# A change to a kernel

A Trainium2 kernel in raw Bass. Each change is traced through the code before it is run; then its result is given, and at the end why.

## The inputs

From the reference program:

~~~python
D_MODEL = 1024
BATCH = 1
SEQ = 512
DEPTH = 1
CHUNK = 64
CONV_CH = D_MODEL
CONV_WIDTH = 31
SG_WIDTH = D_MODEL
SG_HEADS = 8
SG_HEAD_DIM = SG_WIDTH // SG_HEADS
SG_BLOCK = 128
N_GROUPS = 4
EXPERTS_PER_GROUP = 8
N_EXPERTS = N_GROUPS * EXPERTS_PER_GROUP
TOP_K = 2
D_EXPERT = D_MODEL // 2
EXPERT_BLOCK = 256
IN_COLS = 2 * CONV_CH + 2 * SG_WIDTH + 2 * D_MODEL
EPS = 1e-6
N_HEADS_A = 8
HEAD_DIM_A = 64
N_IDX_HEADS = 16
IDX_DIM = 64
TOPK_MAX = 256
N_HEADS_B = 8
QK_NOPE_DIM = 64
QK_ROPE_DIM = 32
V_DIM_B = 64
Q_LORA = 384
KV_LORA = 256
D_MIX = N_HEADS_A * HEAD_DIM_A + N_HEADS_B * V_DIM_B
D_FF = 2816
ROPE_THETA = 10000.0
Q_BLOCK = 128
PROJ_SIZES = (
    N_HEADS_A * HEAD_DIM_A,
    HEAD_DIM_A,
    HEAD_DIM_A,
    N_IDX_HEADS * IDX_DIM,
    IDX_DIM,
    N_IDX_HEADS,
    Q_LORA,
    KV_LORA,
    QK_ROPE_DIM,
)
D_PROJ = sum(PROJ_SIZES)
_drawn_inputs = setup_inputs
def setup_inputs(seed=0):
    out = dict(first_inputs(seed))
    for name, value in second_inputs(seed + 1).items():
        if name != "x":
            out[name + "_2"] = value
    return out
def setup_inputs(seed=0):
    import zlib
    import numpy as np
    out = dict(_drawn_inputs(seed))
    spreads = {}
    factors = {'conv_ln_g': 2.897,
     'sg_ln_g': 3.708,
     'sg_ln_b': 3.307,
     'b_sg': 4.55,
     'b_router_group': 3.818,
     'b_router_expert': 4.312,
     'g_q_lat_2': 5.801,
     'g_kv_lat_2': 3.269,
     'g_ffn2_2': 3.158}
    for name, (base, spread) in spreads.items():
        noise = np.random.default_rng([zlib.crc32(name.encode()), seed]).standard_normal(out[name].shape)
        drawn = base * np.exp(spread * noise) if base else spread * noise
        out[name] = __import__('jax').numpy.asarray(drawn.astype(out[name].dtype))
    for name, factor in factors.items():
        out[name] = (out[name] * factor).astype(out[name].dtype)
    return out
~~~

## The kernel

This version passes the check below. Parts that the changes do not touch are left out, as marked.

~~~python
from contextlib import ExitStack
import numpy as np
import concourse.bass as bass
from concourse import mybir
P = 128
T = 512
TT = T // P
D = 1024
KT = D // P
EPS = 1e-6
CONV_W = 31
PAD = CONV_W - 1
# ... lines 13 to 16 left out
GROUPS, PER_GROUP = 4, 8
EXPERTS = GROUPS * PER_GROUP
D_EXP = 512
TOP = 2
CAP, CAP_BITS = 64, 6
PASSES = (TOP * T) // CAP + EXPERTS
# ... lines 23 to 25 left out
BIG = 1.0e5
# ... lines 27 to 31 left out
NOPE, ROPE, VB = 64, 32, 64
# ... lines 33 to 60 left out
K_HALF = 1220
K_CA = 1224
K_SA, K_CBT, K_SB = K_CA + T, K_CA + 2 * T, K_CA + 3 * T
K_N = K_CA + 4 * T
def constants():
# ... lines 66 to 70 left out
    def rotation(starts, half):
        m = np.zeros((P, P), np.float32)
        for s in starts:
            for j in range(half):
                m[s + half + j, s + j] = -1
                m[s + j, s + half + j] = 1
# ... lines 77 to 82 left out
    c[:, K_HALF] = p // CAP
# ... lines 84 to 93 left out
def program(nc, A, out):
    with ExitStack() as ctx:
# ... lines 96 to 99 left out
        const = sb("const", K_N)
# ... lines 101 to 118 left out
        ident, ones = const[:, K_ID:K_ID + P], const[:, K_ONE:K_ONE + P]
# ... lines 120 to 142 left out
        NR = GROUPS + EXPERTS
# ... lines 144 to 146 left out
        gather_row = sb("gather_row", PASSES + 4, I32)
        scatter_row = sb("scatter_row", PASSES + 4, I32)
        row_weight = sb("row_weight", PASSES + 4)
        S_TURN, S_SLOT, S_END = 0, PASSES + 1, 2 * PASSES + 2
        sched = sb("schedule", 2 * PASSES + 2 + EXPERTS, I32)
# ... lines 152 to 154 left out
        e_int = sb("expert_of_pass", 2 * PASSES, I32)
# ... lines 156 to 210 left out
        psum = ctx.enter_context(nc.psum_tensor("psum", [P, 8, T], F32))
# ... lines 212 to 262 left out
        dchain = sem("dve_step")
# ... lines 264 to 406 left out
        def x1_ready(eng, half, t):
            if t < TT - 1:
                eng.wait_ge(x1_r, (TT - 1) * half + t + 1)
            else:
                group_read(eng, G_WO + half)
# ... lines 412 to 418 left out
        def sp_block1(sp):
            sp.dma_start(const[:, 0:K_UP], A["consts"][:, 0:K_UP]).then_inc(consts_in, 16)
# ... lines 421 to 438 left out
            sp.dma_start(const[:, K_UP:K_N], A["consts"][:, K_UP:K_N]).then_inc(tables_in, 16)
# ... lines 440 to 896 left out
        def residual_rows(dve, half):
            dve.wait_ge(xb_out, 32)
            for t in range(TT):
                if t < TT - 1:
                    dve.wait_ge(row_done, (TT - 1) * half + t + 1)
                else:
                    dve.wait_ge(w_used, C_WO + 4 * half + 4)
                rows = x1_tok[:, t, half * HALF:half * HALF + HALF]
                ins = dve.tensor_tensor(rows, bank(G_WO + half, t), rows, ALU.add)
                ins.then_inc(x1_r if t < TT - 1 else evac[(G_WO + half) % 2], 1)
        moe = {n: sem("moe_" + n) for n in (
            "h_tok", "h_dram", "scale", "exp_in", "exp", "onehot", "rank", "pos", "table",
            "tables", "x_t", "x", "gu", "act", "prod", "h_t", "h", "y", "pass", "done", "begun", "sum_t", "sums", "drained", "pair")}
        gathered = [sem(f"moe_gathered{b}") for b in range(2)]
        scattered = [sem(f"moe_scattered{b}") for b in range(2)]
        w_gu = [sem(f"moe_gate_up_in{b}") for b in range(WSLOTS)]
        w_dn = [sem(f"moe_down_in{b}") for b in range(WSLOTS)]
        y_in = [sem(f"expert_rows_in{t}") for t in range(TT)]
        idx_r = sem("moe_index_ready")
        wr_in = sem("router_in")
        h_dram = nc.dram_tensor("normed_rows", (2 * T, HALF), F32, kind="Internal").ap()
        y_dram = nc.dram_tensor("expert_rows", (2 * TOP * T, HALF), F32, kind="Internal").ap()
        SC = [0]
        def scratch(*dims):
            n = int(np.prod(dims))
            o = SC[0]
            SC[0] += n
            assert SC[0] <= 2560
            t = raw_[:, o:o + n]
            if len(dims) == 2:
                t = t.rearrange("p (a b) -> p a b", b=dims[1])
            if len(dims) == 3:
                t = t.rearrange("p (a b c) -> p a b c", b=dims[1], c=dims[2])
            return t
        lg = scratch(TT, NR)
        g_max, g_sel, g_w, v1, v2, i1, i2, den = (scratch(TT, 1) for _ in range(8))
        token_scale = scratch(TT, 1)
        g_tmp, g_hot = scratch(TT, GROUPS), scratch(TT, GROUPS)
        e_all = scratch(TT, GROUPS, PER_GROUP)
        es, e_tmp, e_hot = scratch(TT, PER_GROUP), scratch(TT, PER_GROUP), scratch(TT, PER_GROUP)
        ex = scratch(TT, GROUPS + 1)
        hot = [scratch(TT, EXPERTS) for _ in range(TOP)]
        hots, place = scratch(TT, EXPERTS), scratch(TT, EXPERTS)
        w_tok = [scratch(TT, 1) for _ in range(TOP)]
        pos_f = scratch(TT, TOP)
        n_tok, n_pass, p_end, p_base = (scratch(EXPERTS) for _ in range(4))
        ids = scratch(EXPERTS)
        NA, NPS = TT * TOP, PASSES + 4
        slot_f, pass_f, choice = scratch(TT, TOP), scratch(TT, TOP), scratch(TT, TOP)
        held = scratch(NA, 2, NPS)
        slot_hot = sq_[:, :].rearrange("p (a s) -> p a s", s=P)
        pass_hot = stat_mean[:, 0:NA * NPS].rearrange("p (a n) -> p a n", n=NPS)
        over = scratch(EXPERTS, T // CAP)
        e_of = scratch(PASSES)
        late = raw_[:, 2560:2560 + PASSES * EXPERTS].rearrange("p (n e) -> p n e", e=EXPERTS)
        pos = pos_i[:, :].rearrange("p (t j) -> p t j", j=TOP)
        def iota(n):
            return const[:, K_IOTA:K_IOTA + n]
        def expert_rows(name, e, k):
            src = A[name].rearrange("o e (h p k) n -> (o e) p h k n", p=P, k=k)
            return src[e] if isinstance(e, int) else src[bass.ds(e, 1)].rearrange("o p h k n -> p (o h) k n")
        def load_gate_up(sp, e, b):
            for w, name in enumerate(("w_expert_gate", "w_expert_up")):
                sp.dma_start(wgu[b][:, w, :, :].rearrange("p (h k) n -> p h k n", h=2),
                             expert_rows(name, e, KT // 2)).then_inc(w_gu[b], 16)
        def load_down(sp, e, b):
            sp.dma_start(wd[b].rearrange("p (h k) n -> p h k n", h=2), expert_rows("w_expert_down", e, 2)).then_inc(
                w_dn[b], 16)
        def sp_router(sp):
            wv = A["w_router_group"].rearrange("o (k p) e -> p (o k) e", p=P)
            we = A["w_router_expert"].rearrange("o (k p) e -> p (o k) e", p=P)
            with nc.allow_non_contiguous_dma(reason="router weights"):
                sp.dma_start(wr[:, :, 0:GROUPS], wv).then_inc(wr_in, 16)
                sp.dma_start(wr[:, :, GROUPS:NR], we).then_inc(wr_in, 16)
                sp.dma_start(br[:, 0:GROUPS], A["b_router_group"].to_broadcast([P, GROUPS])).then_inc(wr_in, 16)
                sp.dma_start(br[:, GROUPS:NR], A["b_router_expert"].to_broadcast([P, EXPERTS])).then_inc(wr_in, 16)
        def sp_moe(sp):
            sp.wait_ge(w_used, C_WO)
            load_gate_up(sp, 0, 0)
            load_down(sp, 0, 0)
            sp.wait_ge(lo_r, 4 * KT)
            load_gate_up(sp, 1, 1)
            load_down(sp, 1, 1)
            sp.wait_ge(w_used, C_WO + 8)
            load_down(sp, 2, 2)
            for t in range(TT):
                sp.wait_ge(moe["h_tok"], t + 1)
                sp.dma_start(h_dram[2 * P * t:2 * P * (t + 1), :].rearrange("(p h) d -> p (h d)", h=2),
# ... lines 985 to 991 stand in the diff
                load_gate_up(sp, e, b)
                sp.wait_ge(moe["pass"], end + 1)
                load_down(sp, e, b)
            with sp.Fori(1, EXPERTS // WSLOTS) as i:
                for b in range(WSLOTS):
                    reload(i * WSLOTS + b, b, sched[0:1, bass.ds(S_END + WSLOTS * i - WSLOTS + b, 1)])
            for e in range(EXPERTS // WSLOTS * WSLOTS, EXPERTS):
                reload(e, e % WSLOTS, sched[0:1, S_END + e - WSLOTS:S_END + e - WSLOTS + 1])
            sp.wait_ge(moe["done"], 1)
            sp.wait_ge(moe["drained"], 1)
            for t in range(TT):
                sp.dma_start(y_tok[:, t, :, :].rearrange("p j d -> p (j d)"),
                             y_dram[2 * TOP * P * t:2 * TOP * P * (t + 1), :].rearrange(
                                 "(p r) d -> p (r d)", r=2 * TOP)).then_inc(y_in[t], 16)
        def logits_part(pe, k):
            if k < 4:
                pe.wait_ge(xt_a, k + 1)
            elif k % 2 == 0:
                pe.wait_ge(xt_a, 3 + k // 2)
            else:
                pe.wait_ge(xt_d, (k - 3) // 2)
            if k == 0:
                pe.wait_ge(gain_r, 1)
            for t in range(TT):
                mm = pe.matmul(psum[:, 0, t * 64:t * 64 + NR], xt_part[k % 4][:, t * P:(t + 1) * P], wr[:, k, :],
                               start=(k == 0 and t == 0), stop=(k == KT - 1 and t == TT - 1))
            mm.then_inc(lg_u, 1)
        def pe_moe(pe):
            pe.wait_ge(xt_a, 4)
            for t in range(TT):
                x1_ready(pe, 1, t)
                for k in range(4, KT):
                    mm = pe.transpose(psum[:, k - 3, t * P:(t + 1) * P], x1_tok[:, t, k * P:(k + 1) * P], ident)
                    if t == TT - 1:
                        mm.then_inc(rows_t, 1)
            for k in range(4, KT):
                logits_part(pe, k)
            pe.wait_ge(moe["onehot"], 1)
            every = hots.rearrange("p t e -> p (t e)")
            pe.matmul(psum[:, 1, 0:P], const[:, K_UP:K_UP + P], every, start=True, stop=False)
            for t in range(1, TT):
                n = (TT - t) * EXPERTS
                pe.matmul(psum[:, 1, P - n:P], ones, every[:, 0:n], start=False, stop=False)
            mm = pe.matmul(psum[:, 1, P:2 * P], ones, every, start=False, stop=True)
            mm.then_inc(moe["rank"], 1)
            pe.wait_ge(moe["pos"], 1)
            for a in range(NA):
                mm = pe.matmul(psum[:, 1, 256:256 + 2 * NPS], slot_hot[:, a, :], held[:, a, :, :].rearrange(
                    "p f n -> p (f n)"), start=(a == 0), stop=(a == NA - 1))
            mm.then_inc(moe["table"], 1)
            def turn(n, b):
                pe.wait_ge(gathered[b], 16 * (n // 2 + 1) if isinstance(n, int) else n * 8 + (16 - 8 * b))
                if not isinstance(n, int) or n >= 2:
                    pe.wait_ge(moe["x"], n - 1)
                for c in range(4):
                    mm = pe.transpose(psum[:, b, c * P:(c + 1) * P], xg[b].rearrange("p (i c) -> p c i", c=4)[:, c, :], ident)
                mm.then_inc(moe["x_t"], 1)
            def gate_up(n, b, w, halfway):
                for k in range(KT):
                    if k == KT // 2 and halfway is not None:
                        halfway()
                    for q in range(2):
                        mm = pe.matmul(psum[q * CAP:(q + 1) * CAP, 2 + b, :].rearrange("p (w n) -> p w n", w=2),
                                       xgT[b][:, k % 4, (k // 4) * CAP:(k // 4 + 1) * CAP],
                                       wgu[w][:, :, k, q * 256:(q + 1) * 256], start=(k == 0), stop=(k == KT - 1))
                mm.then_inc(moe["gu"], 1)
            def down(n, b, w):
                for k in range(4):
                    for q in range(2):
                        mm = pe.matmul(psum[q * CAP:(q + 1) * CAP, 6 + b, :],
                                       heT[b][:, k % 2, (k // 2) * CAP:(k // 2 + 1) * CAP],
                                       wd[w][:, k, q * T:(q + 1) * T], start=(k == 0), stop=(k == 3))
                mm.then_inc(moe["pass"], 1)
            def turns_of(n):
                return pe.value_load(sched[0:1, n:n + 1] if isinstance(n, int) else sched[0:1, bass.ds(S_TURN + n, 1)],
                                     min_val=0, max_val=EXPERTS // WSLOTS)
            def slot_of(n):
                return pe.value_load(sched[0:1, S_SLOT + n:S_SLOT + n + 1] if isinstance(n, int)
                                     else sched[0:1, bass.ds(S_SLOT + n, 1)], min_val=0, max_val=WSLOTS - 1)
            def first_half(n, b, halfway):
                turns, slot = turns_of(n), slot_of(n)
                def gate_up_of(w):
                    pe.wait_ge(w_gu[w], turns * 32 + 32)
                    gate_up(n, b, w, halfway)
                pe.wait_ge(moe["x"], n + 1)
                with pe.If(slot < 1):
                    gate_up_of(0)
                with pe.Else():
                    with pe.If(slot < 2):
                        gate_up_of(1)
                    with pe.Else():
                        gate_up_of(2)
            def turn_h(n, b):
                pe.wait_ge(moe["prod"], n + 1)
                for c in range(2):
                    mm = pe.transpose(psum[:, 4 + b, c * P:(c + 1) * P],
                                      h_sg[b].rearrange("p (i c) -> p c i", c=2)[:, c, :], ident)
                mm.then_inc(moe["h_t"], 1)
            def second_half(n, b):
                turns, slot = turns_of(n), slot_of(n)
                def down_of(w):
                    pe.wait_ge(w_dn[w], turns * 16 + 16)
                    down(n, b, w)
                pe.wait_ge(moe["h"], n + 1)
                if not isinstance(n, int) or n >= 2:
                    pe.wait_ge(moe["y"], n - 1)
                with pe.If(slot < 1):
                    down_of(0)
                with pe.Else():
                    with pe.If(slot < 2):
                        down_of(1)
                    with pe.Else():
                        down_of(2)
            def two(i):
                for b in range(2):
                    n = 2 * i + b
# ... lines 1108 to 1117 stand in the diff
            total = pe.value_load(sched[0:1, S_END + EXPERTS - 1:S_END + EXPERTS], min_val=1, max_val=PASSES)
            with pe.Fori(1, PASSES // 2) as i:
                with pe.If(i * 2 < total):
                    two(i)
            for t in range(TT):
                pe.wait_ge(moe["sums"], t + 1)
                for k in range(KT):
                    mm = pe.transpose(psum[:, k, t * P:(t + 1) * P], y_sum[:, t, k * P:(k + 1) * P], ident)
                    if t == TT - 1:
                        mm.then_inc(moe["sum_t"], 1)
        def act_moe(act):
            for t in range(TT):
                x1_ready(act, 1, t)
                act.wait_ge(rsq_r, 4 * TT + t)
                act.activation(junk[:, :], x1_tok[:, t, HALF:D], ACT.Square, accum_out=stat(R_B, t)).then_inc(rsq_r, 1)
            for k in (4, 6):
                act.wait_ge(rows_t, 3 * KT + k + 1)
                act.wait_ge(lg_u, k - 3)
                act.activation(xt_part[k % 4], psum[:, k - 3, :], ACT.Copy).then_inc(xt_a, 1)
            act.wait_ge(mean_r, 3)
            act.activation(stat(R_SUM), stat(R_SUM), ACT.Sqrt, bias=eps_col, scale=1.0 / D).then_inc(rroot_r, 1)
            act.wait_ge(moe["scale"], 1)
            for t in range(TT):
                act.activation(h_tok[:, t, :], x1_tok[:, t, :], ACT.Identity, scale=token_scale[:, t, :]).then_inc(
                    moe["h_tok"], 1)
            act.wait_ge(moe["exp_in"], 2)
            act.activation(ex, ex, ACT.Exp).then_inc(moe["exp"], 1)
            def pass2(n, b):
                act.wait_ge(moe["gu"], n + 2)
                if not isinstance(n, int) or n >= 2:
                    act.wait_ge(moe["h_t"], n - 1)
                act.activation(h_sg[b], psum[:, 2 + b, 0:256], ACT.Silu).then_inc(moe["act"], 1)
            def two(i):
# ... lines 1151 to 1157 stand in the diff
                with act.If(i * 2 < total):
                    two(i)
        def dve_moe(dve):
            dve.wait_ge(tables_in, 48)
            dve.tensor_tensor(both_gains, gain_of("norm_final_g"), gain_of("g_ffn1_2"), ALU.mult).then_inc(gain_r, 1)
            dve.wait_ge(w_lo, C_WO + 8)
            for j in range(TOP):
                dve.tensor_scalar(choice[:, :, j:j + 1], const[:, K_TOK:K_TOK + TT].unsqueeze(2), float(TOP), j - BIG,
                                  ALU.mult, ALU.add)
            dve.tensor_scalar(over, iota(T // CAP).unsqueeze(1).to_broadcast([P, EXPERTS, T // CAP]), float(CAP), None,
                              ALU.mult)
            dve.tensor_scalar(ids, iota(EXPERTS), -AWAY * (PER_GROUP + 1.0), None, ALU.add)
            residual_rows(dve, 1)
            for k in (5, 7):
                dve.wait_ge(rows_t, 3 * KT + k + 1)
                dve.wait_ge(lg_u, k - 3)
                dve.tensor_copy(xt_part[k % 4], psum[:, k - 3, :]).then_inc(xt_d, 1)
            dve.wait_ge(rsq_r, 5 * TT)
            dve.tensor_tensor(stat(R_SUM), stat(R_A), stat(R_B), ALU.add).then_inc(mean_r, 1)
            dve.wait_ge(rroot_r, TT + 3)
            dve.reciprocal(token_scale.rearrange("p t o -> p (t o)"), stat(R_SUM)).then_inc(moe["scale"], 1)
            dve.wait_ge(lg_u, KT)
            def bc(t, n):
                return t.to_broadcast([P, TT, n])
            def counts(n):
                return iota(n).unsqueeze(1).to_broadcast([P, TT, n])
            def link(ins):
                dlink(dve, ins)
            def first_max(vals, n, best, where, one_hot, tmp):
                link(dve.tensor_reduce(best, vals, AX.X, ALU.max))
                link(dve.tensor_tensor(tmp, vals, bc(best, n), ALU.is_equal))
                link(dve.scalar_tensor_tensor(out=tmp, in0=tmp, scalar=-AWAY, in1=counts(n), op0=ALU.mult, op1=ALU.add))
                link(dve.tensor_reduce(where, tmp, AX.X, ALU.min))
                link(dve.tensor_tensor(one_hot, tmp, bc(where, n), ALU.is_equal))
            lg_ps = psum[:, 0, 0:TT * 64].rearrange("p (t e) -> p t e", e=64)[:, :, 0:NR]
            dve.wait_ge(moe["scale"], 1)
            link(dve.tensor_tensor(lg, lg_ps, bc(token_scale, NR), ALU.mult))
            link(dve.tensor_tensor(lg, lg, br.unsqueeze(1).to_broadcast([P, TT, NR]), ALU.add))
            gl = lg[:, :, 0:GROUPS]
            first_max(gl, GROUPS, g_max, g_sel, g_hot, g_tmp)
            link(dve.tensor_tensor(e_all, lg[:, :, GROUPS:NR].rearrange("p t (g j) -> p t g j", g=GROUPS),
                                   g_hot.unsqueeze(3).to_broadcast([P, TT, GROUPS, PER_GROUP]), ALU.mult))
            link(dve.tensor_reduce(es, e_all.rearrange("p t g j -> p t j g"), AX.X, ALU.add))
            first_max(es, PER_GROUP, v1, i1, e_hot, e_tmp)
            link(dve.scalar_tensor_tensor(out=es, in0=e_hot, scalar=FAR, in1=es, op0=ALU.mult, op1=ALU.add))
            first_max(es, PER_GROUP, v2, i2, e_hot, e_tmp)
            for j, i_ in enumerate((i1, i2)):
                link(dve.scalar_tensor_tensor(out=i_, in0=g_sel, scalar=float(PER_GROUP), in1=i_, op0=ALU.mult,
                                              op1=ALU.add))
                link(dve.tensor_tensor(hot[j], ids.unsqueeze(1).to_broadcast([P, TT, EXPERTS]), bc(i_, EXPERTS),
                                       ALU.is_equal))
            dve.tensor_tensor(hots, hot[0], hot[1], ALU.add).then_inc(moe["onehot"], 1)
            dve.tensor_tensor(ex[:, :, 0:GROUPS], gl, bc(g_max, GROUPS), ALU.subtract).then_inc(moe["exp_in"], 1)
            dve.tensor_tensor(ex[:, :, GROUPS:GROUPS + 1], v2, v1, ALU.subtract).then_inc(moe["exp_in"], 1)
            dve.wait_ge(moe["exp"], 1)
            link(dve.tensor_reduce(g_w, ex[:, :, 0:GROUPS], AX.X, ALU.add))
            link(dve.tensor_scalar(den, ex[:, :, GROUPS:GROUPS + 1], 1.0, None, ALU.add))
            link(dve.tensor_tensor(den, den, g_w, ALU.mult))
            link(dve.reciprocal(w_tok[0], den))
            link(dve.tensor_tensor(w_tok[1], w_tok[0], ex[:, :, GROUPS:GROUPS + 1], ALU.mult))
            dve.wait_ge(moe["rank"], 1)
            link(dve.tensor_reduce(n_tok, psum[:, 1, P:2 * P].rearrange("p (t e) -> p e t", e=EXPERTS), AX.X, ALU.add))
            link(dve.tensor_tensor(over, n_tok.unsqueeze(2).to_broadcast([P, EXPERTS, T // CAP]), over, ALU.is_gt))
            link(dve.tensor_reduce(n_pass, over, AX.X, ALU.add))
            link(dve.tensor_scalar(n_pass, n_pass, 1.0, None, ALU.max))
            link(dve.tensor_tensor_scan(p_end, ones[:, 0:EXPERTS], n_pass, 0.0, ALU.mult, ALU.add))
            link(dve.tensor_tensor(p_base, p_end, n_pass, ALU.subtract))
            link(dve.tensor_scalar(p_base, p_base, float(CAP), None, ALU.mult))
            link(dve.tensor_tensor(place, psum[:, 1, 0:TT * EXPERTS].rearrange("p (t e) -> p t e", e=EXPERTS),
                                   p_base.unsqueeze(1).to_broadcast([P, TT, EXPERTS]), ALU.add))
            for j in range(TOP):
                link(dve.tensor_tensor(hot[j], hot[j], place, ALU.mult))
                link(dve.tensor_reduce(pos_f[:, :, j:j + 1], hot[j], AX.X, ALU.add))
            link(dve.tensor_copy(pos, pos_f))
            link(dve.tensor_scalar(e_int[:, 0:NA], pos_i[:, :], CAP - 1, None, ALU.bitwise_and))
            link(dve.tensor_scalar(e_int[:, NA:2 * NA], pos_i[:, :], CAP_BITS, None, ALU.arith_shift_right))
            flat = "p t j -> p (t j)"
            link(dve.tensor_copy(slot_f.rearrange(flat), e_int[:, 0:NA]))
            link(dve.tensor_copy(pass_f.rearrange(flat), e_int[:, NA:2 * NA]))
            for q in range(P // CAP):
                dve.tensor_tensor(slot_hot[:, :, q * CAP:(q + 1) * CAP], iota(CAP).unsqueeze(1).to_broadcast([P, NA, CAP]),
                                  slot_f.rearrange(flat).unsqueeze(2).to_broadcast([P, NA, CAP]), ALU.is_equal)
            link(dve.tensor_tensor(pass_hot, iota(NPS).unsqueeze(1).to_broadcast([P, NA, NPS]),
                                   pass_f.rearrange(flat).unsqueeze(2).to_broadcast([P, NA, NPS]), ALU.is_equal))
            dve.tensor_tensor(held[:, :, 0, :], pass_hot, choice.rearrange(flat).unsqueeze(2).to_broadcast([P, NA, NPS]),
                              ALU.mult)
            for j in range(TOP):
                ins = dve.tensor_tensor(
                    held[:, :, 1, :].rearrange("p (t j) n -> p t j n", j=TOP)[:, :, j, :],
                    pass_hot.rearrange("p (t j) n -> p t j n", j=TOP)[:, :, j, :],
                    w_tok[j].to_broadcast([P, TT, NPS]), ALU.mult)
            ins.then_inc(moe["pos"], 1)
# ... lines 1250 to 1272 stand in the diff
                dve.tensor_tensor(xgT[b].rearrange("p c (h s) -> p c h s", h=2),
                                  psum[:, b, :].rearrange("p (c h s) -> p c h s", c=4, h=2), gain_bc, ALU.mult).then_inc(
                    moe["x"], 1)
            def product(n, b):
                dve.wait_ge(moe["act"], n + 1)
                dve.tensor_tensor(h_sg[b], h_sg[b], psum[:, 2 + b, 256:512], ALU.mult).then_inc(moe["prod"], 1)
            def pass_(n, b):
                dve.wait_ge(moe["h_t"], n + 1)
                dve.tensor_copy(heT[b], psum[:, 4 + b, 0:256].rearrange("p (c m) -> p c m", m=P)).then_inc(moe["h"], 1)
                product(n + 1, 1 - b)
                rows_in(n + 2, b)
                dve.wait_ge(moe["pass"], n + 2)
                if not isinstance(n, int) or n >= 2:
                    dve.wait_ge(scattered[b], (n - b) * 8)
                w = row_weight[:, n:n + 1] if isinstance(n, int) else row_weight[:, bass.ds(n, 1)]
                dve.tensor_scalar(y_row[b], psum[:, 6 + b, :], w, None, ALU.mult).then_inc(moe["y"], 1)
            rows_in(0, 0)
            rows_in(1, 1)
            product(0, 0)
            for b in range(2):
                pass_(b, b)
            total = dve.value_load(sched[0:1, S_END + EXPERTS - 1:S_END + EXPERTS], min_val=1, max_val=PASSES)
            with dve.Fori(1, PASSES // 2) as i:
                with dve.If(i * 2 < total):
                    for b in range(2):
                        pass_(2 * i + b, b)
            begun = (total + 1) // 2 * 2 + 1
            dve.wait_ge(moe["prod"], begun)
            dve.wait_ge(moe["x"], begun + 1)
            dve.sem_inc(moe["drained"], 1)
            for t in range(TT):
                dve.wait_ge(y_in[t], 16)
                dve.tensor_tensor(y_sum[:, t, :], y_tok[:, t, 0, :], y_tok[:, t, 1, :], ALU.add).then_inc(moe["pair"], 1)
                dve.wait_ge(moe["pair"], t + 1)
                dve.tensor_tensor(y_sum[:, t, :], y_sum[:, t, :], x1_tok[:, t, :], ALU.add).then_inc(moe["sums"], 1)
            for k in range(KT):
                dve.wait_ge(moe["sum_t"], k + 1)
                dve.tensor_copy(xT[:, k, :], psum[:, k, :]).then_inc(x_r, 1)
        def pool_moe(pool):
            pool.wait_ge(lg_u, KT)
            pool.memset(ar1[:, 24576:25600], 0.0).then_inc(idx_r, 1)
            pool.wait_ge(moe["tables"], 1)
            pool.wait_ge(moe["h_dram"], 16 * TT)
            def gather(n, b):
                if not isinstance(n, int) or n >= 2:
                    pool.wait_ge(moe["x_t"], n - 1)
                g = gather_row[:, n:n + 1] if isinstance(n, int) else gather_row[:, bass.ds(n, 1)]
                pool.tensor_copy(g_cur[b][:, :], g).then_inc(idx_r, 1)
                first = isinstance(n, int) and n < 3
                pool.wait_ge(idx_r, 2 + n if first else 2 * n - 1)
                pool.sem_inc(moe["begun"], 1)
                pool.indirect_dma_start(xg[b], None, h_dram[:, :], bass.IndirectOffsetOnAxis(ap=g_cur[b][:, 0:1], axis=0),
                                        bounds_check=2 * T - 1, oob_is_err=False).then_inc(gathered[b], 16)
            def scatter(n, b):
                s = scatter_row[:, n:n + 1] if isinstance(n, int) else scatter_row[:, bass.ds(n, 1)]
                if not isinstance(n, int) or n >= 2:
                    pool.wait_ge(scattered[b], (n - b) * 8)
                pool.tensor_copy(s_cur[b][:, :], s).then_inc(idx_r, 1)
                pool.wait_ge(idx_r, 2 * n + 6)
                pool.wait_ge(moe["y"], n + 1)
                pool.sem_inc(moe["begun"], 1)
                pool.indirect_dma_start(y_dram[:, :], bass.IndirectOffsetOnAxis(ap=s_cur[b][:, 0:1], axis=0), y_row[b], None,
                                        bounds_check=2 * TOP * T - 1, oob_is_err=False).then_inc(scattered[b], 16)
# ... lines 1336 to 1341 stand in the diff
                    scatter(2 * i + b, b)
            two(0)
            total = pool.value_load(sched[0:1, S_END + EXPERTS - 1:S_END + EXPERTS], min_val=1, max_val=PASSES)
            with pool.Fori(1, PASSES // 2) as i:
                with pool.If(i * 2 < total):
                    two(i)
            written = (total + 1) // 2 * 16
            for b in range(2):
                pool.wait_ge(scattered[b], written)
                pool.wait_ge(gathered[b], written + (32 - 16 * b))
            pool.sem_inc(moe["done"], 1)
        SQ_BEFORE, STD_BEFORE = 0, 0
        fgate_r = sem("ffn_gate_ready")
        fhi_r = sem("ffn_hi_ready")
        flo_r = sem("ffn_lo_ready")
        fscaled_r = sem("ffn_gate_scaled")
        fprod_r = sem("ffn_products_scaled")
        s2_r = sem("second_squares_read")
        var_r = sem("second_mean_scaled")
        sums = ar3[:, 24576:25088]
        sums2 = stat_mean[:, :]
        root1 = ar3[:, 25088:25600]
        over_root = stat_std[:, :].unsqueeze(1).to_broadcast([P, 2, T])
        cnt_std = (STD_BEFORE + 1, STD_BEFORE + 5 + 1)
        def sp_ffn(sp, j):
            gate = A[f"w{j + 1}_gate_2"].rearrange("o (k p) n -> p (o k) n", p=P)
            up = A[f"w{j + 1}_up_2"].rearrange("o (k p) n -> p (o k) n", p=P)
            down = A[f"w{j + 1}_down_2"].rearrange("o (k p) n -> p (o k) n", p=P)
            H = CN // 2
            def load_group(g, i=0):
                c = (g + 2 * i) * H
                cols = slice(c, c + H) if isinstance(c, int) else bass.ds(c, H)
                for k in range(4):
                    load_chunk(sp, C_UP[j] + 4 * g + k + 8 * i, (C_UP[j] + k) % RAW, gate[:, 2 * k:2 * k + 2, cols],
                               up[:, 2 * k:2 * k + 2, cols])
            with sp.Fori(0, N_UP // 2) as i:
                for g in range(2):
                    load_group(g, i)
            load_group(N_UP - 1)
            def load_down(kp, i=0):
                r = 2 * kp + 4 * i
                rows = slice(r, r + 2) if isinstance(r, int) else bass.ds(r, 2)
                for half in range(2):
                    load_chunk(sp, C_DN[j] + 2 * kp + half + 4 * i, (C_DN[j] + 2 * kp + half) % RAW,
                               down[:, rows, half * CN:half * CN + CN])
            with sp.Fori(0, N_UP // 2) as i:
                for kp in range(2):
                    load_down(kp, i)
            load_down(N_UP - 1)
        def pe_ffn(pe, j):
            mul_first(pe, C_UP[j], G_UP[j], (4 + 2 * j) * KT)
            group_read(pe, G_UP[j] - 1)
            total_squares(pe, sums, 7)
            if j == 0:
                total_squares(pe, sums2, 6)
                pe.wait_ge(s2_r, 1)
            pe.wait_ge(std_r, cnt_std[j])
            mul_groups(pe, C_UP[j] + 4, G_UP[j] + 1, N_UP - 1, hhi, hlo)
            group_read(pe, G_DN[j] - 2)
            def down(kp, i=0):
                pe.wait_ge(flo_r, N_UP * j + kp + 1 + 2 * i)
                for half in range(2):
                    if kp == 0 and half == 1:
                        group_read(pe, G_DN[j] - 1)
                    c0, g = C_DN[j] + 2 * kp + half, G_DN[j] + half
                    s = c0 % SPLIT
                    pe.wait_ge(w_lo, c0 + 1 + 4 * i)
                    for a in range(CK):
                        kt = 2 * kp + a + 4 * i
                        if isinstance(kt, int):
                            x_h, x_l = ahi[:, kt, :], alo[:, kt, :]
                        else:
                            x_h = ahi[:, bass.ds(kt, 1), :].rearrange("p o n -> p (o n)")
                            x_l = alo[:, bass.ds(kt, 1), :].rearrange("p o n -> p (o n)")
                        for m in range(4):
                            f = slice(m * P, m * P + P)
                            mm = mm3(pe, bank(g, m), whi[:, s, a, f], wlo[:, s, a, f], x_h, x_l,
                                     kp == 0 and a == 0, kp == N_UP - 1 and a == CK - 1)
                    mm.then_inc(w_used, 1)
            down(0)
# ... lines 1422 to 1463 left out
        def dve_ffn(dve, j):
# ... lines 1465 to 1534 left out
            for half in range(2):
                g = G_DN[j] + half
                dve.wait_ge(w_used, C_DN[j] + 2 * (N_UP - 1) + half + 1)
                for m in range(4):
                    k = 4 * half + m
# ... lines 1540 to 1572 left out
        rot_of = {"A": const[:, K_RA:K_RA + P], "B": const[:, K_RB:K_RB + P]}
        cos_of = {"A": const[:, K_CA:K_CA + T], "B": const[:, K_CBT:K_CBT + T]}
        sin_of = {"A": const[:, K_SA:K_SA + T], "B": const[:, K_SB:K_SB + T]}
# ... lines 1576 to 1655 left out
        def pe_mix(pe):
# ... lines 1657 to 1686 left out
            def rotate(h):
# ... lines 1688 to 1690 left out
                pe.matmul(psum[0:HQ, 6 + h % 2, :], const[0:HQ, K_RB:K_RB + HQ], qB[0:HQ, h, :], start=True,
# ... lines 1692 to 1724 left out
        def act_mix(act):
# ... lines 1726 to 1760 left out
            for h in range(HB):
                act.wait_ge(mx["k_nope"], h // 2 + 1)
                half = slice(h % 2 * NOPE, h % 2 * NOPE + NOPE)
                act.activation(kB[0:NOPE, h, :], psum[half, h // 2, :], ACT.Copy).then_inc(mx["k_nope_in"], 1)
# ... lines 1765 to 1800 left out
        def dve_mix(dve):
# ... lines 1802 to 1863 left out
            triangle = const[:, K_CB + 384:K_CB + 512]
# ... lines 1865 to 1896 left out
            def softmax_in(u):
                kind, h, b = units[u]
                S = P * (b + 1)
                if kind == "B":
                    bias, scale = const[:, K_CB + 384 - P * b:K_CB + 512], float(HQ) ** -0.5
# ... lines 1902 to 2060 left out
~~~

## The check

Each version is built for the chip and then run in the instruction-level simulator with its race detector on. The run must end, and the outputs must be finite and agree with the reference within bounds. A version can fail by a data race, a semaphore race, a deadlock, NaN or inf, wrong values, a read of memory that it has not written, or a refusal by the build. The simulator fills memory that was never written with NaN and refuses most reads of bytes that still belong to an earlier tile. The race detector takes semaphore waits and drains, with what follows from them, as order. Queue order serves between TensorE's matmuls and transposes, except in the row-tile case below; on another engine it does not order a compute instruction's write after an earlier compute instruction's read, whatever the distance. It also counts as data races, when nothing orders them, two engines on one PSUM bank and 32-partition quadrant, reads included; two matmuls from different row tiles of one tiling mode into one bank and quadrant; and two Pool instructions in which different Q7 cores both read or both write the same 16 partitions, the cores being counted from each operand's start partition. A wait on an engine's compute instruction covers its earlier compute instructions. Most reads of SBUF or PSUM bytes last written under another tensor's name are refused, padding included.

## Change 1, to the kernel above

~~~diff
--- before.py
+++ after.py
@@ -985,7 +985,7 @@
                              h_tok[:, t, :]).then_inc(moe["h_dram"], 16)
             sp.wait_ge(moe["h_dram"], 16 * TT)
             load_gate_up(sp, 2, 2)
-            sp.wait_ge(moe["tables"], 1)
+            sp.wait_ge(moe["tables"], 2)
             def reload(e, b, before):
                 end = sp.value_load(before, min_val=0, max_val=PASSES)
                 sp.wait_ge(moe["gu"], end + 1)
@@ -1108,10 +1108,10 @@
                     first_half(n + 1, 1 - b, lambda: turn_h(n, b))
                     turn(n + 2, b)
                     second_half(n, b)
-            pe.wait_ge(moe["tables"], 1)
             pe.sem_inc(moe["pass"], 1)
             pe.sem_inc(moe["gu"], 1)
             turn(0, 0)
+            pe.wait_ge(moe["tables"], 2)
             turn(1, 1)
             first_half(0, 0, None)
             two(0)
@@ -1151,7 +1151,7 @@
                 for b in range(2):
                     pass2(2 * i + b + 1, 1 - b)
             pass2(0, 0)
-            act.wait_ge(moe["tables"], 1)
+            act.wait_ge(moe["tables"], 2)
             two(0)
             total = act.value_load(sched[0:1, S_END + EXPERTS - 1:S_END + EXPERTS], min_val=1, max_val=PASSES)
             with act.Fori(1, PASSES // 2) as i:
@@ -1250,23 +1250,24 @@
             link(dve.tensor_tensor(late, p_end.unsqueeze(1).to_broadcast([P, PASSES, EXPERTS]),
                                    iota(PASSES).unsqueeze(2).to_broadcast([P, PASSES, EXPERTS]), ALU.is_le))
             link(dve.tensor_reduce(e_of, late, AX.X, ALU.add))
+            dve.wait_ge(moe["table"], 1)
+            half = const[:, K_HALF:K_HALF + 1]
+            slots = psum[:, 1, 256:256 + 2 * NPS].rearrange("p (f n) -> p f n", f=2)
+            link(dve.tensor_scalar(scatter_row[:, :], slots[:, 0, :], BIG, None, ALU.add))
+            link(dve.tensor_scalar(e_int[:, 0:NPS], scatter_row[:, :], 1, None, ALU.arith_shift_right))
+            dve.tensor_scalar(gather_row[:, :], e_int[:, 0:NPS], 2.0, half, ALU.mult, ALU.add).then_inc(moe["tables"], 1)
+            link(dve.tensor_scalar(scatter_row[:, :], scatter_row[:, :], 2.0, half, ALU.mult, ALU.add))
+            link(dve.tensor_copy(row_weight[:, :], slots[:, 1, :]))
             link(dve.tensor_scalar(e_of, e_of, float(EXPERTS - 1), None, ALU.min))
+            dve.wait_ge(moe["tables"], 1)
             link(dve.tensor_scalar(e_int[:, 0:PASSES], e_of, 11.0, None, ALU.mult))
             link(dve.tensor_scalar(sched[:, S_TURN:S_TURN + PASSES], e_int[:, 0:PASSES], 5, None, ALU.arith_shift_right))
             link(dve.scalar_tensor_tensor(out=sched[:, S_SLOT:S_SLOT + PASSES], in0=sched[:, S_TURN:S_TURN + PASSES],
                                           scalar=-float(WSLOTS), in1=e_of, op0=ALU.mult, op1=ALU.add))
             link(dve.memset(sched[:, S_TURN + PASSES:S_TURN + PASSES + 1], (EXPERTS - 1) // WSLOTS))
             link(dve.memset(sched[:, S_SLOT + PASSES:S_SLOT + PASSES + 1], (EXPERTS - 1) % WSLOTS))
-            link(dve.tensor_copy(sched[:, S_END:S_END + EXPERTS], p_end))
-            dve.wait_ge(moe["table"], 1)
-            half = const[:, K_HALF:K_HALF + 1]
-            slots = psum[:, 1, 256:256 + 2 * NPS].rearrange("p (f n) -> p f n", f=2)
-            link(dve.tensor_scalar(e_int[:, 0:NPS], slots[:, 0, :], BIG, None, ALU.add))
-            link(dve.tensor_scalar(scatter_row[:, :], e_int[:, 0:NPS], 2.0, half, ALU.mult, ALU.add))
-            link(dve.tensor_scalar(e_int[:, 0:NPS], e_int[:, 0:NPS], 1, None, ALU.arith_shift_right))
-            link(dve.tensor_scalar(gather_row[:, :], e_int[:, 0:NPS], 2.0, half, ALU.mult, ALU.add))
-            dve.tensor_copy(row_weight[:, :], slots[:, 1, :]).then_inc(moe["tables"], 1)
-            dve.wait_ge(moe["tables"], 1)
+            dve.tensor_copy(sched[:, S_END:S_END + EXPERTS], p_end).then_inc(moe["tables"], 1)
+            dve.wait_ge(moe["tables"], 2)
             gain_bc = row_gain[:, :].rearrange("p (c h) -> p c h", h=2).unsqueeze(3).to_broadcast([P, 4, 2, CAP])
             def rows_in(n, b):
                 dve.wait_ge(moe["x_t"], n + 1)
@@ -1336,6 +1337,7 @@
             gather(0, 0)
             gather(1, 1)
             gather(2, 0)
+            pool.wait_ge(moe["tables"], 2)
             def two(i):
                 for b in range(2):
                     gather(2 * i + 3 + b, 1 - b)
~~~

### Trace

1. Hunks in order.
 - SP: the wait on `tables` before `reload` goes from 1 to 2.
 - PE: the `tables` wait moves from before the two `sem_inc` lines to between `turn(0, 0)` and `turn(1, 1)`, and becomes 2. It touches `pass`, `gu`, `gathered[0]`, `x_t` and PSUM banks 0 and 1.
 - ACT: the wait after `pass2(0, 0)` becomes 2.
 - DVE: the row tables are computed before the schedule. `scatter_row` is the intermediate in place of `e_int`. `gather_row` increments `tables` to 1, and the `p_end` copy into `sched` increments it to 2. Waits of 1 and 2 follow.
 - Pool: a wait of 2 is added after `gather(2, 0)`. The opening wait of 1 stays.

2. SP. `reload` starts with `sp.value_load(before...)` on `sched[.., S_END..]`. The last write of those bytes is the copy that carries increment 2. `load_gate_up(sp, 2, 2)` stood before the wait already, so its position is unchanged.

3. PE, the counters. `pass` and `gu` are now raised to 1 earlier. Could a waiter pass too soon? ACT's `pass2(0, 0)` needs `gu` at 2, and only the last matmul of `first_half(0, ...)` gives that, which stands after the wait of 2. SP needs `gu >= end + 1` with end at least 1, and only after `tables` 2. DVE's first wait on `pass` is `n + 2` = 2. No waiter accepts the value 1.

4. PE, `turn(0, 0)`. It waits `gathered[0] >= 16`, then transposes `xg[0]` into `psum[:, 0, ...]`. It reads neither `sched` nor `row_weight`. While it runs, DVE may be reading bank 1 through `slots`, which is a different bank. DVE's last read of bank 0 before the MoE turns is `lg_ps`, in a linked instruction ahead of the `onehot` increment, and PE waited on `onehot` and then on `pos`. Bank 0 is therefore free.

5. PE, `turn(1, 1)`. It writes bank 1. DVE reads bank 1 twice in this stretch: `scatter_row` from `slots[:, 0, :]` and `row_weight` from `slots[:, 1, :]`. The second read now comes after increment 1. Can the transpose meet it? `pe.wait_ge(moe["tables"], 2)` stands before `turn(1, 1)`, and the increment to 2 belongs to a DVE instruction after the linked `row_weight` copy. A collision is excluded by that line; a wait of 1 would have left it open.

6. ACT. `pass2(0, 0)` was already ahead of its wait. Its read of bank 2 needs `gu` 2, hence `tables` 2 through PE. The `total` load of `sched` follows ACT's own wait of 2.

7. DVE, the arithmetic. PASSES = 16 + 32 = 48 and NPS = 52. `e_int` has 96 columns, so 0:52 fits. For token 5, choice 1: the held value is 11 - 100000, the table gives it back, and adding BIG gives 11. `scatter_row` holds 11, the shift gives 5, `gather_row` = 10 + half, and `scatter_row` in place = 22 + half. The former code gave 2*11 + half and 2*(11>>1) + half, the same values. An empty slot gives 100000, so gather 100000 + half and scatter 200000 + half, both outside the bounds 1023 and 2047 as before. `half` is 0 or 1 from `p // 64`. The shift reads I32 `scatter_row` and writes `e_int`, also I32, so its operand types match the former form.

8. DVE, ordering. The first `scatter_row` write is linked, then the shift reads it and is linked. The `gather_row` instruction reads `e_int` and has no link, only the `tables` increment. The next two instructions write `scatter_row` and `row_weight`, neither of which it reads or writes. The rewrite of `scatter_row` follows the linked shift that read it. Then `e_of` is clamped in place; its producer `tensor_reduce` was linked. The next write that meets `gather_row`'s input is `e_int[:, 0:PASSES]`. Is that write after read left to queue order? `dve.wait_ge(moe["tables"], 1)` stands directly before it, and only the `gather_row` instruction can have met it. The body of `dlink` is not printed; every linked chain in this stretch uses it.

9. DVE, the schedule. `sched` TURN uses `e_int`, SLOT uses TURN and `e_of`, then come two memsets and the END copy of `p_end`. The parts are 0:49, 49:98 and 98:130, within 2*48 + 2 + 32 = 130. `sched` has all entries written by increment 2, and DVE waits for 2 before `rows_in` and its own `total`.

10. Semaphore race on `tables`. The two increments come from one engine, and the second is issued after a wait on the first. A wait of 1 can be met first only by `gather_row`; a wait of 2 needs both.

11. Pool. After `tables` 1, `gather(0, 0)`, `gather(1, 1)` and `gather(2, 0)` read `gather_row`, which is complete. `idx_r` is 1 after the memset, and the copies give 2, 3, 4, matching `2 + n`. `gather(2, 0)` needs `x_t >= 1`, which comes from `turn(0, 0)`. That turn needs only `gathered[0]` 16, not `tables` 2, so no cycle forms. If Pool stalls there, DVE still reaches increment 2 alone, since its path contains only waits on `table` and `tables` 1.

12. Pool, sharing of `gathered[0]`. Gather 2 adds 16 more, but it is issued only after `x_t` 1, by which point the wait for 16 has been passed. The Trainium skill's DMA page warns about two transfers in flight filling one count; here the slots are separated by that wait.

13. Early gather against live scratch. `xg` now lands while DVE still reads `late`, `e_of` and `p_end` in `raw_`. Can they overlap? The declaration of `xg` is left out. The printed `pool.memset(ar1[:, 24576:25600], 0.0)` runs from `lg_u` KT onward, while DVE's scratch is live, and its 1024 columns match two 512-column buffers. If that is `xg`, the memset already needed the region to be disjoint from scratch, and nothing printed contradicts this.

14. Scatter and loop. In `two(0)`, `gather(3, 1)` waits `idx_r` 5 and `scatter(0, 0)` waits 6; the added wait changes no count. Scatter reads `scatter_row` after `tables` 2, so the in-place rewrite is over. A middle trip, i = 5: scatter 10 waits `scattered[0]` 80, as before. The final trips and the `gathered` and `scattered` totals are untouched.

15. Weighing. No fault was met. The riskiest new accesses are DVE's late read of bank 1 against `turn(1, 1)`, closed by PE's wait of 2, and the reuse of `e_int`, closed by DVE's wait of 1. What remains uncertain is the unprinted placement of `xg` and `g_cur`. The forecast is that the version passes.

Verdict before the run: it passes the check (chance of passing: 91 in 100).

### Result

The version passed the check. It also gave the right result on a Trainium2 chip.

## Why change 1 passed

A near version failed with a data race:

~~~text
PsumBankConflict: PSUM bank conflict (core 0): PE WRITE(psum) and the earlier DVE READ(psum) both use PSUM bank 1, partitions 0-31, and nothing orders them: the earlier instruction is DVE instruction #502 and engine PE is only synchronized with DVE instructions through #500.
Prior Instruction I-9684 : DVE TensorCopy wait:S[dve_step]>=54 out=[dt.float32@row_weight_set:[[52, 128], [1, 52]]] in=[dt.float32@psum_set+820:[[4096, 128], [1, 52]]]  update:S[dve_step]++1
[cut]
~~~

From that version to this one:

~~~diff
--- before.py
+++ after.py
@@ -1109,10 +1109,9 @@
                     turn(n + 2, b)
                     second_half(n, b)
-            pe.wait_ge(moe["table"], 1)
             pe.sem_inc(moe["pass"], 1)
             pe.sem_inc(moe["gu"], 1)
             turn(0, 0)
+            pe.wait_ge(moe["tables"], 2)
             turn(1, 1)
-            pe.wait_ge(moe["tables"], 2)
             first_half(0, 0, None)
             two(0)
~~~

The narrowest place is PSUM bank 1. DVE raises `tables` to 1 on the `gather_row` instruction, and only afterwards reads `slots[:, 1, :]` into `row_weight`. That first increment releases Pool's gathers, and `turn(1, 1)` transposes into `psum[:, 1, ...]`. `pe.wait_ge(moe["tables"], 2)` stands before `turn(1, 1)`. The second increment is on the `p_end` copy, after the linked `row_weight` copy, so the read is over.

`turn(0, 0)` may run earlier because it writes bank 0. No cycle forms: `gather(2, 0)` needs `x_t` 1 from `turn(0, 0)`, and DVE's path to increment 2 waits for neither of them.

The near version had `pe.wait_ge(moe["table"], 1)` first and the wait of 2 after `turn(1, 1)`. Its message names the DVE TensorCopy into `row_weight` reading `psum_set+820`, which is 512 + 256 + 52, the second half of `slots` in bank 1. PE was ordered only through DVE #500, likely the `gather_row` instruction, reached through `tables` 1, Pool and `gathered`; the copy is #502. The PE write is not named and is likely `turn(1, 1)`.

The rule that any two engines on one bank and quadrant need an order is stated by the check and the message. The Trainium skill's PSUM page agrees, and says such an overlap raises a hardware error.

The trace in hindsight. The forecast was right. Step 5 decided it, and its remark that a wait of 1 "would have left it open" fits the near run, where PE was ordered only through #500.

Two steps hold false words, neither affecting the outcome.
- Step 11: "its path contains only waits on `table` and `tables` 1". The links wait too; the message prints `wait:S[dve_step]>=54` on the `row_weight` copy.
- Step 13: "while DVE still reads `late`". The last read of `late` is the linked `tensor_reduce` into `e_of`, before `tables` reaches 1; only `e_of` and `p_end` are still read.

Step 13 guessed at the unprinted place of `xg`, and step 8 leaned on the unprinted `dlink`. The passing run met no fault from either.

To carry over. When one ready count is split so that consumers start earlier, list the producer's PSUM reads that come after the first increment, and check that each PE write to the same bank waits for a count raised after them, not merely for the data it consumes.
